# A change to a kernel

A Trainium2 kernel in Tile. Each change is traced through the code before it is run; then its result is given, and at the end why.

## The inputs

From the reference program:

~~~python
D_MODEL = 1024
BATCH = 1
SEQ = 512
DEPTH = 2
HEAD_DIM = 64
N_Q_HEADS = 8
N_KV_HEADS = 2
GQA_GROUP = N_Q_HEADS // N_KV_HEADS
WINDOW = 128
ROPE_THETA = 10000.0
RET_HEADS = 4
RET_QK_DIM = 128
RET_V_DIM = 2 * RET_QK_DIM
RET_CHUNK = 128
RET_THETA = 10000.0
D_FF = 4 * D_MODEL
EPS = 1e-6
ATT_Q = N_Q_HEADS * HEAD_DIM
ATT_KV = N_KV_HEADS * HEAD_DIM
RET_QK = RET_HEADS * RET_QK_DIM
RET_V = RET_HEADS * RET_V_DIM
SPLIT_SIZES = (ATT_Q, ATT_KV, ATT_KV, RET_QK, RET_QK, RET_V, RET_V, D_MODEL, D_MODEL)
W_IN = sum(SPLIT_SIZES)
SPLIT_POINTS = tuple(int(v) for v in np.cumsum(SPLIT_SIZES)[:-1])
kernel_name = "hybrid_swa_sink_retention_gated"
_drawn_inputs = setup_inputs
def setup_inputs(seed: int = 0) -> dict:
    key = jax.random.key(seed)
    ks = jax.random.split(key, 12)
    f32 = jnp.float32
    def nrm(k, shape, fan_in):
        return jax.random.normal(k, shape, f32) * (fan_in ** -0.5)
    return {
        "x": jax.random.normal(ks[0], (BATCH, SEQ, D_MODEL), f32),
        "g_mix": 1.0 + 0.05 * jax.random.normal(ks[1], (DEPTH, D_MODEL), f32),
        "w_in": nrm(ks[2], (DEPTH, D_MODEL, W_IN), D_MODEL),
        "sinks": 0.5 * jax.random.normal(ks[3], (DEPTH, N_Q_HEADS), f32),
        "w_a": nrm(ks[4], (DEPTH, ATT_Q, D_MODEL), ATT_Q),
        "w_b": nrm(ks[5], (DEPTH, RET_V, D_MODEL), RET_V),
        "w_out": nrm(ks[6], (DEPTH, D_MODEL, D_MODEL), D_MODEL),
        "g_mlp": 1.0 + 0.05 * jax.random.normal(ks[7], (DEPTH, D_MODEL), f32),
        "w_up": nrm(ks[8], (DEPTH, D_MODEL, D_FF), D_MODEL),
        "w_down": nrm(ks[9], (DEPTH, D_FF, D_MODEL), D_FF),
        "g_final": 1.0 + 0.05 * jax.random.normal(ks[10], (D_MODEL,), f32),
    }
def setup_inputs(seed=0):
    import zlib
    import numpy as np
    out = dict(_drawn_inputs(seed))
    spreads = {}
    factors = {'sinks': 7.584}
    for name, (base, spread) in spreads.items():
        noise = np.random.default_rng([zlib.crc32(name.encode()), seed]).standard_normal(out[name].shape)
        drawn = base * np.exp(spread * noise) if base else spread * noise
        out[name] = __import__('jax').numpy.asarray(drawn.astype(out[name].dtype))
    for name, factor in factors.items():
        out[name] = (out[name] * factor).astype(out[name].dtype)
    return out
~~~

## The kernel

This version passes the check below. Parts that the changes do not touch are left out, as marked.

~~~python
from contextlib import ExitStack
from functools import partial
import numpy as np
import concourse.bass as bass
import concourse.tile as tile
from concourse import mybir
from concourse._compat import with_exitstack
from concourse.masks import make_identity
F32 = mybir.dt.float32
F32R = mybir.dt.float32r
AF = mybir.ActivationFunctionType
ALU = mybir.AluOpType
# ... lines 13 to 16 left out
D = 1024
KD = D // P
DEPTH = 2
# ... lines 20 to 47 left out
PARKED = (("w_b", 0), ("w_b", 2), ("w_out", 6), ("w_up", 4), ("w_up", 6))
VALUES = (("w_in", 22), ("sum", 0), ("sum", 1), ("w_in", 24), ("sum", 2), ("sum", 3), ("w_in", 32))
H = T // 2
CROSSED = (0, 1, 4, 5, 2, 3, 6, 7)
def unit_order(last):
    def plain(name, *at):
        return [(name, i) for i in range(*at)]
    def pairs(src, *firsts):
        return [("pair", j, part, src) for j in firsts for part in range(4)]
    if last:
        order = plain("w_in", 22) + plain("w_a", 4)
        order += [("value", block, u) for block in range(len(VALUES)) for u in range(2)]
        order += plain("w_in", 26, 30) + plain("w_in", 34, 46)
    else:
        order = plain("w_in", 26) + plain("w_a", 4) + plain("w_in", 26, 46)
    order += pairs("w_b", 0, 2) + plain("w_b", 4, 8)
    order += plain("w_out", 2) + pairs("w_out", 2, 4, 6)
    for what, q, i in mlp_sequence():
        if what == "first":
            order += plain("w_up", 4)
        elif what == "pair":
            order += pairs("w_up", 8 * q + 2 * i)
        elif what == "down":
# ... lines 71 to 74 left out
def mlp_sequence():
    seq = [("first", 0, 0), ("pair", 0, 2), ("pair", 0, 3)]
    for q in range(3):
        for i in range(4):
            seq += [("down", q, i), ("pair", q + 1, i)]
    return seq + [("last", 3, 0)]
def wide(chunk):
    return FIRST_WIDE <= chunk < LAST_WIDE
# ... lines 83 to 103 left out
def decoder(ctx, tc, xT, x_first, w_in, w_a, w_b, w_out, w_up, w_down, tables, decay, band, triangles, g_last, out):
    nc = tc.nc
    weights = {"w_in": w_in, "w_a": w_a, "w_b": w_b, "w_out": w_out, "w_up": w_up, "w_down": w_down}
    const = ctx.enter_context(tc.tile_pool(name="const", bufs=1))
    wpool = ctx.enter_context(tc.tile_pool(name="wpool", bufs=3))
    tmp = ctx.enter_context(tc.tile_pool(name="tmp", bufs=6))
# ... lines 110 to 115 left out
    def temp(name="t"):
        return tmp.tile([P, T], F32, tag="t", name=name)
    def big(name, dtype=F32):
        return tmp.tile([P, 2, T], dtype, tag="big", name=name, bufs=7)
    def bank(pool, name):
        return pool.tile([P, T], F32, tag=pool.name, name=name)
    n_gain, n_sink = 2 * DEPTH * KD, DEPTH * N_Q
    little_x = const.tile([P, P + KD * T], F32, name="x")
# ... lines 124 to 128 left out
    slots = Slots([const.tile([P, 4, T], F32R, name=f"r{i}") for i in range(14)])
    spill, aside = (dram.tile([P, KD, T], F32, name=n) for n in ("spill", "aside"))
# ... lines 131 to 137 left out
        return wpool.tile([P, UNIT], F32, tag="raw", name="raw")
# ... lines 139 to 143 left out
    def load_until(n):
        while state["loaded"] < min(n, len(order)):
            i = state["loaded"]
            layer, name, j = order[i][:3]
            if name == "pair":
                load_part(i)
            elif name == "value":
# ... lines 151 to 160 left out
    AHEAD_VALUES = tuple(("w_in", k) for k in range(KD // 2))
    park = {at: dram.tile([P, 4, T], F32, name="park_%s_%d" % at) for at in PARKED + AHEAD_VALUES}
    def is_parked(i):
        return order[i][1] == "pair" and (order[i][4], order[i][2]) in park
    def load_part(i):
        layer, _, j, part, src = order[i]
        one, two = (weights[src][layer, j + a] for a in range(2))
# ... lines 168 to 179 left out
        elif part == 1:
            raws[i] = big("raw2").rearrange("p a t -> p (a t)")
            nc.sync.dma_start(raws[i][:, RIGHT], one[:, RIGHT])
    def load_value(i):
        layer, _, block, u = order[i]
        name, n = VALUES[block]
        raws[i] = raw_tile()
        if name == "w_in":
            nc.sync.dma_start(raws[i], w_in[layer, n + u])
        else:
            for j, side in enumerate((LEFT, RIGHT)):
                nc.sync.dma_start(raws[i][:, side], park["w_in", 2 * u + j][:, n, :])
    def raws_ahead(layer, src, j):
        two = [big("ahead").rearrange("p a t -> p (a t)") for _ in range(2)]
        if src == "w_in":
            at = (LEFT, RIGHT)[j % 2]
            for side, one, other in ((LEFT, 22, 32), (RIGHT, 24, 30)):
                nc.sync.dma_start(two[0][:, side], w_in[layer, one + j // 2][:, at])
                nc.sync.dma_start(two[1][:, side], w_in[layer, other + j // 2][:, at])
# ... lines 199 to 202 left out
    def sums_ahead(src, j, two):
        w1, w2 = two
        s1 = temp("ahead1")
        nc.vector.tensor_tensor(s1, w2[:, RIGHT], w2[:, LEFT], ALU.add)
# ... lines 207 to 211 left out
    def add_part(i):
        part = order[i][3]
        if part == 0:
            w2 = raws[i + 3]
            nc.vector.tensor_tensor(raws[i][:, RIGHT], w2[:, RIGHT], w2[:, LEFT], ALU.add)
        elif part == 1:
            w1 = raws[i - 1]
            nc.vector.tensor_tensor(raws[i][:, LEFT], w1[:, RIGHT], w1[:, LEFT], ALU.subtract)
        elif part == 2:
            raws[i] = big("raw3").rearrange("p a t -> p (a t)")
# ... lines 222 to 224 left out
    def split_until(n):
        while state["split"] < min(n, len(order)):
            i = state["split"]
            load_until(i + 3)
            paired = order[i][1] == "pair"
# ... lines 230 to 240 left out
                    wpool.tile([P, UNIT + P], F32R, tag=n, name=n)[:, a : a + UNIT] for n, a in zip(("hi", "lo"), first)
                )
            for at in (LEFT,) if paired and order[i][3] == 3 else halves(i):
                if i == 0 and at.start == 0:
                    nc.vector.tensor_copy(hi[:, at], raw[:, at])
                else:
                    nc.scalar.activation(hi[:, at], raw[:, at], AF.Copy)
# ... lines 248 to 263 left out
    nc.scalar.activation(eps, f32(ones)[:, 0:1], AF.Copy, scale=EPS)
    warm = bank(ps_aux, "warm")
    for _ in range(WARM):
# ... lines 267 to 284 left out
    def split(hi, lo, src, scale=None):
        if scale is None:
            nc.scalar.activation(hi, src, AF.Copy)
            nc.vector.tensor_tensor(lo, src, f32(hi), ALU.subtract)
        else:
            nc.scalar.activation(hi, src, AF.Copy, scale=scale)
            nc.vector.scalar_tensor_tensor(lo, src, scale, f32(hi), ALU.mult, ALU.subtract)
    xs, x_homes = [], []
    def new_input():
        x_homes[:] = [slots.four() for _ in range(KD // 2)]
        xs[:] = [(x_homes[k // 2][0][:, k % 2, :], x_homes[k // 2][0][:, 2 + k % 2, :]) for k in range(KD)]
# ... lines 296 to 313 left out
    def chunk(name, layer, moving, evacuate, rate=1.0):
        hi, lo = unit(name, layer)
        n = len(moving)
        ps = bank(ps_mm, "mm")
        pairs = [((hi[:, k * P : (k + 1) * P], lo[:, k * P : (k + 1) * P]), moving[k]) for k in range(n)]
        advance(rate)
        products(ps, pairs[: n // 2], True, False)
        advance(rate)
        products(ps, pairs[n // 2 :], False, True)
        evacuate(ps)
    def group(name, layer, moving, evacuates, meanwhile=None):
        banks = [bank(ps_mm, "mm") for _ in range(4)]
        for u in range(4):
            hi, lo = unit(name, layer)
            for j in range(2):
                k = 2 * u + j
                for c, ps in enumerate(banks):
                    cols = slice(j * T + c * P, j * T + (c + 1) * P)
                    products(ps, [((hi[:, cols], lo[:, cols]), moving[k])], k == 0, k == KD - 1)
# ... lines 333 to 338 left out
    def two_chunks(name, layer, moving, evacuates, meanwhile=None):
        banks = [bank(ps_mm, "mm") for _ in range(2)]
        for u in range(2):
            hi, lo = unit(name, layer)
            for j in range(4):
                k = 4 * u + j
                for c, ps in enumerate(banks):
                    cols = slice((2 * j + c) * P, (2 * j + c + 1) * P)
                    products(ps, [((hi[:, cols], lo[:, cols]), moving[k])], k == 0, k == KD - 1)
# ... lines 348 to 352 left out
    def square_sum(acc, src, first):
        if first:
            nc.scalar.activation(acc, src, AF.Square)
        else:
            sq = temp("sq")
            nc.scalar.activation(sq, src, AF.Square)
            nc.vector.tensor_tensor(acc, acc, sq, ALU.add)
    def sum_parts(acc, folded=True):
        sh = tmp.tile([P, T], F32R, tag="sh", name="sh", bufs=1)
        if folded:
            upper, lower = slice(0, P // 2), slice(P // 2, P)
            rest = temp("rest")[upper, :]
            nc.scalar.activation(rest, acc[lower, :], AF.Copy)
            nc.vector.tensor_tensor(rest, rest, acc[upper, :], ALU.add)
# ... lines 367 to 371 left out
    def inverse_rms_apart(both, n, dest):
# ... lines 373 to 375 left out
        own = temp("own")[:, :P]
# ... lines 377 to 383 left out
    def inverse_rms_halved(both, n, dest):
# ... lines 385 to 387 left out
        own = temp("own")[:, : T // 2]
# ... lines 389 to 392 left out
        for rows, cols in sides:
            for there, _ in sides:
                nc.scalar.activation(dest[there, cols], own[rows, :], AF.Copy)
# ... lines 396 to 402 left out
    def scaled_input(k, which):
        split(*xs[k], x[:, k, :], gain[:, which * KD + k : which * KD + k + 1])
    def squared_input(k, which):
        if k == 0:
            acc_of[which] = tmp.tile([P, T], F32, tag="acc", name="acc", bufs=1)
# ... lines 408 to 417 left out
    def turns(f):
        four = x[:, 4 * f : 4 * f + 4, :]
        two = []
        def turn(n):
            if f:
                two[:] = two[1:] or [both[:, i, :] for both in [big("turned")] for i in range(2)]
            new = two[0] if f else temp("turned")
# ... lines 425 to 431 left out
    def end(layer, uT):
        homes.extend(slots.four()[0] for _ in range(4))
        gains = [temp("gains") for _ in range(2)]
        for f in range(2):
            nc.sync.dma_start(gains[f], g_last[:, f * T : (f + 1) * T])
        two = [big("x0") for _ in range(2)]
        x0 = [two[b // 2][:, b % 2, :] for b in range(NB)]
        sums = [small.tile([P, 8], F32, tag="st", name="st") for _ in range(NB)]
# ... lines 440 to 449 left out
        banks = [bank(ps_mm, "mm") for _ in range(NB)]
        for u in range(4):
            weights = unit("w_down", layer)
            split_until(state["next"] + 2 + u)
            for j in range(2):
                k = 2 * u + j
                for b, ps in enumerate(banks):
                    multiply(ps, k, b, weights, k == 0, k == KD - 1)
        steps = [(b, at) for b in range(NB) for at in ((slice(0, T),) if b < NB - 1 else (slice(0, H), slice(H, T)))]
        def seeded(b, at):
            ps = bank(ps_mm, "mm")[:, : at.stop - at.start]
            nc.scalar.activation(by_rows(ps), by_tokens(1, b)[:, at.start // P : at.stop // P, :], AF.Copy)
            return ps
        units = [unit("w_down", layer) for _ in range(4)]
        ahead = seeded(*steps[0])
        for b, ps in enumerate(banks):
            so_far = sums[b][:, 0:1]
            nc.vector.tensor_tensor(by_rows(x0[b]), by_tokens(0, b), by_rows(ps), ALU.add)
            nc.scalar.activation(temp("sq"), x0[b], AF.Square, accum_out=so_far)
            nc.vector.tensor_scalar(so_far, so_far, 1.0 / D, EPS, ALU.mult, ALU.add)
            nc.vector.tensor_tensor(x0[b], x0[b], gains[0], ALU.mult)
        for i, (b, at) in enumerate(steps):
            ps = ahead
            if i + 1 < len(steps):
                ahead = seeded(*steps[i + 1])
            for k in range(KD):
# ... lines 476 to 478 left out
            nc.scalar.activation(temp("sq")[:, at], ps, AF.Square, accum_out=more)
            if at.start == 0:
                o = temp("o")
            nc.vector.tensor_tensor(o[:, at], ps, gains[1][:, at], ALU.mult)
            if at.stop < T:
                nc.vector.scalar_tensor_tensor(so_far, more, 1.0 / D, so_far, ALU.mult, ALU.add)
# ... lines 485 to 489 left out
            nc.scalar.activation(x0[b][:, first], x0[b][:, first], AF.Copy, scale=more)
# ... lines 491 to 494 left out
    to_load, to_sum = [(0, *at) for at in PARKED], []
    def load_ahead():
        if to_load:
            to_sum.append((*to_load[0][1:], raws_ahead(*to_load.pop(0))))
    def sum_ahead():
        if to_sum:
            with tc.issue_after(last_low[0]):
                sums_ahead(*to_sum.pop(0))
    def ahead():
        sum_ahead()
        load_ahead()
    def layer_body(layer):
        last_layer = layer == DEPTH - 1
# ... lines 508 to 515 left out
        def sum_input(by_form, b, ks):
            (b11, b12), (b21, b22) = ((t[:, :, :H], t[:, :, H:]) for t in b)
            f = [big("sums").rearrange("p a (b t) -> p (a b) t", t=H) for _ in range(2)]
# ... lines 519 to 528 left out
        def scaled_pair(ks, which):
            b = [big("xg") for _ in range(2)]
            for part, g in ((0, ks), (1, ks + 4)):
                for i in range(2):
                    col = which * KD + g + i
                    nc.scalar.activation(b[part][:, i, :], x[:, g + i, :], AF.Copy, scale=gain[:, col : col + 1])
# ... lines 535 to 541 left out
        def narrow_pair(pool, step, form, block, put):
# ... lines 543 to 547 left out
            b, a, e = (bank(pool, "mm")[:, :H] for _ in range(3))
            eu, z = temp("eu"), big("z")
            part = unit("pair", layer)
            multiply(a, part, True, block(0, 0))
            ins = nc.scalar.activation(b, a, AF.Copy).ins
            step(ins)
            multiply(e, part, False, form(0))
            ins = nc.scalar.activation(eu[:, :H], e, AF.Copy).ins
            step(ins)
            part = unit("pair", layer)
            multiply(b, part, True, form(1), False)
            ins = nc.scalar.activation(eu[:, H:], b, AF.Copy).ins
# ... lines 560 to 562 left out
            part = unit("pair", layer)
            multiply(b, part, True, form(2), False)
            ins = nc.vector.tensor_tensor(z[:, 1, SECOND], b, eu[:, :H], ALU.add).ins
            step(ins)
            multiply(e, part, False, block(1, 1), False)
            ins = nc.vector.tensor_tensor(z[:, 0, SECOND], e, eu[:, H:], ALU.add).ins
            step(ins)
            part = unit("pair", layer)
# ... lines 571 to 574 left out
        def scaled_tables(i):
            raw, t = big("rawtab"), big("tab")
# ... lines 577 to 579 left out
        def rotate(ps, tabs, early=False):
            a, b = temp("rot"), temp("rot2")
            nc.scalar.activation(b[0:64, :], ps[64:128, :], AF.Copy)
            nc.scalar.activation(b[64:128, :], ps[0:64, :], AF.Copy)
            if early:
                nc.scalar.activation(a, ps, AF.Copy)
            nc.vector.tensor_tensor(a, a if early else ps, tabs[0], ALU.mult)
            nc.vector.tensor_tensor(b, b, tabs[1], ALU.mult)
            nc.vector.tensor_tensor(a, a, b, ALU.add)
            return a
        q_t = [slots.four() for _ in range(2)]
# ... lines 591 to 598 left out
        def stats():
            rms_mix.finish()
            attn_tabs.extend(scaled_tables(0))
        def squares():
            for k in range(KD):
# ... lines 604 to 607 left out
        def rstd_columns():
            for b in range(NB):
                own = temp("sm")[:, :P]
                nc.vector.tensor_tensor_reduce(
                    own, rstd()[:, b * P : (b + 1) * P], ident, 1.0, 0.0, ALU.mult, ALU.add, rcol[:, b : b + 1]
# ... lines 613 to 617 left out
        def put_k(ps):
            r = rotate(ps, attn_tabs, layer == 0)
            lo = big("klo")[:, 0, :]
            for g in range(N_KV):
                nc.scalar.activation(kh[g], r, AF.Copy)
# ... lines 623 to 626 left out
        def put_v(ps):
            r = big("v")[:, 0, :]
            if layer == 0:
                nc.scalar.activation(r, ps, AF.Copy)
            nc.vector.tensor_tensor(r, r if layer == 0 else ps, rstd(), ALU.mult)
            v_box.append(r)
        def turn_v():
# ... lines 634 to 637 left out
            for g in range(N_KV):
# ... lines 639 to 643 left out
                nc.scalar.activation(high[:, :, own], src, AF.Copy)
        qlo = []
        def put_q(c):
            def put(ps):
                r = rotate(ps, attn_tabs, layer == 0 and c < 2)
                if c % 2 == 0:
                    qlo[:] = [big("qlo")]
                lo = qlo[0][:, c % 2, :]
                for g in range(N_KV):
                    nc.scalar.activation(q_s[g][:, c, :], r, AF.Copy)
# ... lines 654 to 657 left out
        all_of(group(
            "w_in",
            layer,
            xs,
# ... lines 662 to 664 left out
        chunk("w_in", layer, xs, put_q(2))
        chunk("w_in", layer, xs, put_q(3))
        turn_v()
        a_t = [slots.four() for _ in range(2)]
        a_h, a_l = a_t[0][0], a_t[1][0]
        def attention():
            p_t = [slots.four() for _ in range(2)]
# ... lines 672 to 692 left out
            def weighted(n):
                at = slice(n * P, (n + 1) * P)
                both = big("whole")
                rest, whole = both[:, 0, :], both[:, 1, :]
                for g in range(N_KV):
# ... lines 698 to 706 left out
                    nc.scalar.activation(rest[own, :], po[other, :], AF.Copy)
                    nc.vector.tensor_tensor(whole[own, :], po[own, :], rest[own, :], ALU.add)
                split(a_h[:, :, at], a_l[:, :, at], whole.rearrange("p (c q) -> p c q", q=P))
            for n in range(NB):
# ... lines 711 to 713 left out
                for c in range(4):
# ... lines 715 to 725 left out
                    if c % 2 == 0:
                        two = big("sm")
                    sm = two[:, c % 2, :]
                    if n == 0:
                        low = temp("low")[:, : 2 * P].rearrange("p (g k) -> p g k", g=2)
                        own = mask[:, P:].unsqueeze(1).broadcast_to([P, 2, P])
                        four = ps.rearrange("p (g a k) -> p g a k", g=2, a=2)
                        nc.vector.tensor_tensor(low, four[:, :, 1, :], own, ALU.add)
# ... lines 734 to 736 left out
                    for g in range(N_KV):
                        nc.vector.tensor_tensor_reduce(
# ... lines 739 to 743 left out
                            ALU.add,
# ... lines 745 to 753 left out
                    nc.vector.tensor_tensor(rc, su, es, ALU.add)
                    nc.vector.reciprocal(rc, rc)
                    if n > 0:
                        nc.vector.tensor_tensor(s3[:, :, :P], s3[:, :, :P], s3[:, :, P:], ALU.add)
# ... lines 758 to 772 left out
            weighted(NB - 1)
            for t in q_t + p_t:
                slots.give(*t[1])
            slots.give(*k_s, *v_s)
        last_exp = []
        background.append(attention())
        def gate(dest):
            def put(ps):
                nc.vector.tensor_tensor(dest, ps, rstd(), ALU.mult)
                nc.scalar.activation(dest, dest, AF.Sigmoid)
            return put
        mixed = [x[:, c, :] for c in range(KD)]
        def put_gate(c):
            def put(ps):
                nc.vector.tensor_tensor(mixed[c], ps, rstd(), ALU.mult)
            return put
        for c in range(KD):
            chunk("w_in", layer, xs, put_gate(c), PACE)
        rq, rk = {}, {}
        ret_tabs = []
        def put_ret(box, h):
            def put(ps):
                if not ret_tabs:
                    ret_tabs.extend(scaled_tables(1))
                hi, lo = slots.one(), slots.one()
                split(view(hi), view(lo), rotate(ps, ret_tabs))
                box[h] = (hi, lo)
            return put
        def qk(h, rate=1.0, between=lambda: None):
            chunk("w_in", layer, xs, put_ret(rk, h), rate)
            between()
            chunk("w_in", layer, xs, put_ret(rq, h), rate)
        rv = {}
        def values(pair, between=lambda: None):
            banks = [bank(ps_mm, "rv") for _ in range(NB)]
            for u in range(4):
                hi, lo = unit("w_in", layer)
                for j in range(2):
                    k = 2 * u + j
                    cols = slice(j * T, (j + 1) * T)
                    for b, ps in enumerate(banks):
                        at = slice(b * P, (b + 1) * P)
                        products(
                            ps, [(tuple(m[:, at] for m in xs[k]), (hi[:, cols], lo[:, cols]))], k == 0, k == KD - 1
                        )
                    advance()
                if u == 0:
                    between()
            for b, ps in enumerate(banks):
                hi, lo = slots.one(), slots.one()
                split(view(hi), view(lo), ps, rcol[:, b : b + 1])
                rv[pair, b] = (hi, lo)
        def raw_forms(by_form, ks):
            b = [big("xr") for _ in range(2)]
            for part, g in ((0, ks), (1, ks + 4)):
                nc.sync.dma_start(b[part], spill[:, g : g + 2, :])
                for i in range(2):
                    col = g_mix * KD + g + i
                    nc.scalar.activation(b[part][:, i, :], b[part][:, i, :], AF.Copy, scale=gain[:, col : col + 1])
            sum_input(by_form, b, ks)
        def all_values(form):
            a, (e, b) = [bank(ps_aux, "rv") for _ in range(2)], [[bank(p, "rv") for p in (q, ps_mm)] for q in (ps_aux, ps_mm)]
            eu, bu = big("eu"), big("bu")
            def keep_values(pair, n, src):
                hi, lo = slots.one(), slots.one()
                split(view(hi), view(lo), src, rcol[:, n : n + 1])
                rv[pair, n] = (hi, lo)
            def multiply(two, moving, start):
                for u in range(2):
                    hi, lo = unit("value", layer)
                    for i in range(2):
                        k, cols = 2 * u + i, slice(i * T, (i + 1) * T)
                        for j, ps in enumerate(two):
                            m = moving[k][:, :, j * P : (j + 1) * P]
                            pair = ((m[:, 0, :], m[:, 1, :]), (hi[:, cols], lo[:, cols]))
                            products(ps, [pair], start and k == 0, k == 3, not start)
            def add_up(pair, two, kept):
                for j in range(2):
                    nc.vector.tensor_tensor(kept[:, j, :], two[j], kept[:, j, :], ALU.add)
                    keep_values(pair, 2 + j, kept[:, j, :])
# ... lines 853 to 869 stand in the diff
            for j in range(2):
                keep_values(1, j, b[j])
        rg, rg_next, rg_tiles = {}, {}, {}
        def put_rg(i):
            def put(ps):
                if i % 2 == 0:
                    two = rg_tiles[i // 2] = big("z")
                    rg[i], rg_next[i + 1] = two[:, 0, :], two[:, 1, :]
                else:
                    rg[i] = rg_next.pop(i)
                nc.vector.tensor_tensor(rg[i], ps, rstd(), ALU.mult)
                if i >= 4:
                    silu(i)
            return put
        def silu(i):
            nc.scalar.activation(rg[i], rg[i], AF.Silu)
        ret = {}
        def at(both, part, j):
            if j == NB - 1:
                return view(both[0][2])[:, T // 2 + part * P : T // 2 + (part + 1) * P]
            return view(both[part][j])[:, : T - j * P]
        class Head:
            def __init__(self, h):
                self.h = h
            def scores(self, js):
                h = self.h
                if js[0] == 0:
                    self.dm = tmp.tile([P, T], F32, tag="acc", name="dm", bufs=1)
                    nc.sync.dma_start(self.dm, decay[:, h, :])
                    self.s = [[slots.one() for _ in range(3)] for _ in range(2)]
                (qh_, ql_), (kh_, kl_) = ([view(s) for s in box[h]] for box in (rq, rk))
                for j in js:
                    n = T - j * P
                    ps = bank(ps_aux, "ret")
                    rows = slice(j * P, (j + 1) * P)
                    s = temp("s")
                    (tile_h, at_h), (tile_l, at_l) = rq[h]
                    if j == NB - 1 and tile_h is tile_l and at_l > at_h:
                        both = tile_h[:, at_h : at_l + 1 : at_l - at_h, j * P :]
                        nc.tensor.matmul(ps[:, : 2 * P], kh_[:, rows], both, start=True, stop=True)
                        nc.tensor.matmul(
                            ps[:, :P], kl_[:, rows], qh_[:, j * P :], start=False, stop=True, skip_group_check=True
                        )
                        nc.scalar.activation(s[:, :P], ps[:, P : 2 * P], AF.Copy)
                        nc.vector.tensor_tensor(s[:, :P], s[:, :P], ps[:, :P], ALU.add)
                        nc.vector.tensor_tensor(s[:, :P], s[:, :P], self.dm[:, :P], ALU.mult)
                    else:
                        pairs = [((kh_[:, rows], kl_[:, rows]), (qh_[:, j * P :], ql_[:, j * P :]))]
                        products(ps[:, :n], pairs, True, True)
                        nc.vector.tensor_tensor(s[:, :n], ps[:, :n], self.dm[:, :n], ALU.mult)
                    split(at(self.s, 0, j), at(self.s, 1, j), s[:, :n])
                if js[-1] == NB - 1:
                    slots.give(*rq.pop(h), *rk.pop(h))
                    self.rr, self.sq = [], []
            def outputs(self, e):
                h = self.h
                ps = bank(ps_aux, "r")
                cols = slice((h % 2) * RET_V + e * P, (h % 2) * RET_V + (e + 1) * P)
                for j in range(NB):
                    vhi, vlo = (view(s) for s in rv[h // 2, j])
                    parts = [at(self.s, part, j) for part in range(2)]
                    if j < NB - 1:
                        products(ps[:, j * P :], [((vhi[:, cols], vlo[:, cols]), parts)], j == 0, j == NB - 2)
# ... lines 933 to 936 left out
                if e == 0:
                    self.both = big("rr")
                r = self.both[:, e, :]
                nc.scalar.activation(r, ps, AF.Copy)
                for a in range(2):
                    nc.vector.tensor_tensor(r[:, T - P :], r[:, T - P :], last[:, a * P : (a + 1) * P], ALU.add)
                q = temp("sq")
                nc.scalar.activation(q, r, AF.Square)
                self.rr.append(r)
                self.sq.append(q)
                if e == 1:
                    slots.give(*self.s[0], *self.s[1])
                    if h % 2:
                        for j in range(NB):
                            slots.give(*rv.pop((h // 2, j)))
                    nc.vector.tensor_tensor(q, self.sq[0], q, ALU.add)
                    self.parts = sum_parts(q)
            def norm(self):
                self.inv = temp("inv")
                (inverse_rms if self.h == 3 else inverse_rms_apart)(self.parts, RET_V, self.inv)
            def finish(self):
                h = self.h
                for e in range(2):
                    z = rg.pop(2 * h + e)
                    nc.vector.tensor_tensor(z, z, self.inv, ALU.mult)
                    nc.vector.tensor_tensor(z, self.rr[e], z, ALU.mult)
                    hi, lo = slots.one(), slots.one()
                    split(view(hi), view(lo), z)
                    ret[2 * h + e] = (hi, lo)
        def retention(pair):
            two = [Head(2 * pair), Head(2 * pair + 1)]
            for head in two:
                for js in ((0, 1), (2, 3)):
                    head.scores(js)
                    yield
            two[0].outputs(0)
            yield
            two[0].outputs(1)
            yield
            two[1].outputs(0)
            yield
            yield
            two[0].norm()
            yield
            two[1].outputs(1)
            yield
            yield
            yield
            two[1].norm()
            yield
            yield
            while 4 * pair + 3 not in rg:
                yield
            for head in two:
                head.finish()
                yield
            for i in (pair, pair + 2):
                homes_r[i] = forms_home()
                by_form_r[i] = homes_r[i][1]
            sum_input(by_form_r, [rg_tiles[2 * pair], rg_tiles[2 * pair + 1]], 2 * pair)
        homes_r, by_form_r = [None] * 4, [None] * 4
        qk(0, PACE)
        for i in range(4):
            chunk("w_in", layer, xs, put_rg(i), PACE)
        load_ahead()
        load_ahead()
        drain()
        rstd_columns()
        with tc.issue_after(last_exp[0]):
            for hs in (slice(0, T // 2), slice(T // 2, T)):
                nc.scalar.activation(x[:, :, hs], x[:, :, hs], AF.Sigmoid)
            for i in range(4):
                silu(i)
# ... lines 1010 to 1018 stand in the diff
        aT = [(a_h[:, c, :], a_l[:, c, :]) for c in range(4)]
        for u in range(4):
            hi, lo = unit("w_a", layer)
            for j in range(2):
                c = 2 * u + j
                ps = bank(ps_mm, "mm")
                pairs = []
                for k in range(4):
                    cols = slice(k * 256 + j * P, k * 256 + (j + 1) * P)
# ... lines 1028 to 1035 stand in the diff
            all_values(form_of(by_form_v))
# ... lines 1037 to 1044 stand in the diff
            qk(3)
            values(1)
# ... lines 1047 to 1053 stand in the diff
                if c % 2 == 0:
                    fresh[:] = [big("gb")]
                gate(fresh[0][:, c % 2, :])(ps)
                if c % 2:
# ... lines 1058 to 1064 stand in the diff
            c = len(gates)
            two = big("gate")
            nc.sync.dma_start(two, aside[:, c : c + 2, :])
            gate_tiles.append(two)
            gates.extend(two[:, j, :] for j in range(2))
        ms = {}
        def split_mixed(c, m):
            hi, lo = slots.one(), slots.one()
            split(view(hi), view(lo), m)
            ms[CROSSED[c]] = (hi, lo)
        def put_mixed(c):
            def put(ps):
                m = gates[c]
                nc.vector.tensor_tensor(m, ps, m, ALU.mult)
                nc.vector.tensor_tensor(m, m, mixed[CROSSED[c]], ALU.add)
                split_mixed(c, m)
            return put
        rT = [tuple(view(s) for s in ret[k]) for k in range(KD)]
        delayed = []
        def delayed_step():
            turn = iter(range(6))
            def step(ins):
                now = next(turn)
                if now in (2, 4) and delayed:
                    with tc.issue_after(ins):
                        delayed.pop(0)()
            return step
        def mixed_pair(c):
            gate_tile()
            two, own = gate_tiles[c // 2], CROSSED[c]
            def put(i, at, src, z):
                return nc.vector.tensor_tensor(two[:, i, at], two[:, i, at], src, ALU.mult)
            narrow_pair(ps_aux if c == 0 else ps_mm, delayed_step(), form_of(by_form_r), block_r, put)
            nc.vector.tensor_tensor(two, two, x[:, own : own + 2, :], ALU.add)
            delayed.extend(partial(split_mixed, c + i, gates[c + i]) for i in range(2))
        def block_r(half, tokens):
            at = slice(tokens * H, tokens * H + H)
            return [tuple(m[:, at] for m in rT[CROSSED[k]]) for k in range(4 * half, 4 * half + 4)]
        for c in (0, 2):
            mixed_pair(c)
        all_of(delayed)
        delayed.clear()
        for t, _ in homes_r:
            slots.give(*t[1])
        homes_m = [forms_home(), None, forms_home(), None]
        by_form_m = [h and h[1] for h in homes_m]
        sum_input(by_form_m, gate_tiles[:2], 0)
        for c in range(4, KD):
            if c % 2 == 0:
                gate_tile()
            chunk("w_b", layer, rT, put_mixed(c))
        for k in range(KD):
            slots.give(*ret.pop(k))
        homes_m[1::2] = [forms_home() for _ in range(2)]
        by_form_m[:] = [h[1] for h in homes_m]
        sum_input(by_form_m, gate_tiles[2:], 2)
        source = xT if layer == 0 else spill
        for c in range(KD):
            nc.sync.dma_start(x[:, c, :], source[:, c, :])
# ... lines 1124 to 1127 left out
        def put_x(c):
            def put(ps):
                nc.vector.tensor_tensor(x[:, c, :], x[:, c, :], ps, ALU.add)
                delayed.append(partial(next_input, c))
            return put
        def add_to_x(c):
            def put(i, at, src, z):
                own = x[:, c + i, at] if isinstance(i, int) else x[:, c : c + 2, at]
                return nc.vector.tensor_tensor(own, own, src, ALU.add)
            return put
        mT = [tuple(view(s) for s in ms[k]) for k in range(KD)]
# ... lines 1139 to 1142 left out
        for c in range(2, KD, 2):
            pool = ps_mm if c == 4 else ps_aux
            narrow_pair(pool, delayed_step(), form_of(by_form_m), block_m, add_to_x(c))
            delayed.extend(partial(next_input, c + i) for i in range(2))
        all_of(delayed)
        for k in range(KD):
            slots.give(*ms.pop(k))
        for t, _ in homes_m:
# ... lines 1151 to 1156 left out
        homes_x = [forms_home() for _ in range(4)]
        by_form = [h[1] for h in homes_x]
        form = form_of(by_form)
        up = [[] for _ in range(4)]
        up_slots = [[] for _ in range(4)]
        def put_up(ps):
            t = temp("up")
# ... lines 1164 to 1168 left out
            up_slots[0].extend((hi, lo))
        def up_home():
# ... lines 1171 to 1173 left out
            return big("uhi", F32R), big("ulo", F32R), []
        def wide_pair(first, close, pool, step):
# ... lines 1176 to 1183 left out
            def join(dest, ps):
                side = temp("side")[:, :H]
                nc.scalar.activation(side, ps[:, H:], AF.Copy)
                nc.vector.tensor_tensor(dest, ps[:, :H], side, ALU.add)
            def join_copied(dest, ps, u):
                nc.vector.tensor_tensor(u[:, :H], u[:, :H], u[:, H:], ALU.add)
                nc.vector.tensor_tensor(u[:, :H], u[:, :H], ps[:, H:], ALU.add)
                nc.vector.tensor_tensor(dest, ps[:, :H], u[:, :H], ALU.add)
            b, a, e = (bank(pool, "mm") for _ in range(3))
            eu, bu, z = temp("eu"), temp("bu"), big("z")
            part = unit("pair", layer)
            multiply(a, part, True, block(0, 0))
            if first:
                nc.tensor.matmul(b, part[0][:, :P], xs[0][0], start=True, stop=True)
            ins = nc.vector.tensor_copy(b, a).ins if close else nc.scalar.activation(b, a, AF.Copy).ins
            step(ins)
            multiply(e, part, False, form(0))
            ins = nc.scalar.activation(eu, e, AF.Copy).ins
            step(ins)
            part = unit("pair", layer)
            multiply(b, part, True, form(1), False)
            ins = nc.scalar.activation(bu, b, AF.Copy).ins
            step(ins)
            multiply(a, part, False, block(1, 0), False)
            join(z[:, 0, :H], a)
            step(ins)
            part = unit("pair", layer)
            multiply(b, part, True, form(2), False)
            join_copied(z[:, 1, H:], b, eu)
            step(ins)
            multiply(e, part, False, block(1, 1), False)
            join_copied(z[:, 0, H:], e, bu)
            step(ins)
            part = unit("pair", layer)
            multiply(b, part, True, form(3), False)
            for half in (1, 0):
                at = slice(half * H, half * H + H)
                if half == 0:
                    join(z[:, 1, at], b)
                factor = rms_mlp.value[:, at].unsqueeze(1).broadcast_to([P, 2, H])
                nc.vector.scalar_tensor_tensor(z[:, :, at], z[:, :, at], 0.0, factor, ALU.max, ALU.mult)
            return z
        def pair(q, i, late):
            c = 8 * q + 2 * i
            pool = ps_aux if i % 2 == 0 else ps_mm
            turn = iter(range(7))
            def step(ins):
                now = next(turn)
                while late and now == BETWEEN[4 - len(late)]:
                    with tc.issue_after(ins), tc.issue_after(last_low[0]):
                        late.pop(0)()
            z = wide_pair(c == FIRST_WIDE + 2, i == 0 and q > 1, pool, step) if wide(c) else narrow_pair(pool, step, form, block, positive)
            all_of(late)
            late.clear()
            hi, lo, own = up_home()
            for i in range(2):
                nc.scalar.activation(z[:, i, :], z[:, i, :], AF.Square)
                split(hi[:, i, :], lo[:, i, :], z[:, i, :])
                up[q].append((hi[:, i, :], lo[:, i, :]))
            up_slots[q].extend(own)
        def put_down(c, last=False):
            def put(ps):
                nc.vector.tensor_tensor(x[:, c, :], x[:, c, :], ps, ALU.add)
                if last:
                    scaled_input(c, g_mix + 2)
                    squared_input(c, g_mix + 2)
                    nc.sync.dma_start(spill[:, c, :], x[:, c, :])
            return put
        def first_hooks():
            def at1():
                rms_mlp.finish()
                sum_input(by_form, scaled_pair(2, g_mlp), 2)
# ... lines 1256 to 1262 stand in the diff
            elif what == "pair":
                pair(q, i, late)
                if (q, i) == (3, 3):
                    old_input()
                    for t, _ in homes_x:
                        slots.give(*t[1])
            elif what == "down":
                if (layer, q, i) == (DEPTH - 1, 2, 2):
                    turning = turns(0)
# ... lines 1272 to 1281 stand in the diff
                new_input()
                load_ahead()
# ... lines 1284 to 1290 stand in the diff
    split_until(1)
    for u in (2, 3):
        for k in (2 * u - 3, 2 * u - 2):
            scaled_input(k, 0)
        split_until(u)
    for k in range(5, KD):
        scaled_input(k, 0)
    for layer in range(DEPTH):
        layer_body(layer)
def _by_chunk(w, cols):
    return w[:, cols].reshape(-1, P, len(cols)).transpose(1, 0, 2)
def _units_group(w, cols):
    t = _by_chunk(w, cols)
    return [t[:, 2 * u : 2 * u + 2].reshape(P, UNIT) for u in range(4)]
def _units_twos(w):
    units = []
    for i in range(0, w.shape[1], 2 * P):
        t = _by_chunk(w, np.arange(i, i + 2 * P))
        units += [t[:, 4 * u : 4 * u + 4].reshape(P, UNIT) for u in range(2)]
    return units
def _units_chunks(w, cols):
    n = UNIT // (w.shape[0] // P)
    return [_by_chunk(w, cols[i : i + n]).reshape(P, UNIT) for i in range(0, len(cols), n)]
def _w_in_units(w):
    r = np.arange
    heads_q = [
        np.concatenate([O_Q + (4 * g + c) * HEAD_DIM + 32 * s + r(32) for s in range(2) for g in range(2)])
        for c in range(4)
    ]
    head_k = np.concatenate([O_K + g * HEAD_DIM + 32 * s + r(32) for s in range(2) for g in range(2)])
    head_v = O_V + r(P)
    def pairs(o, h):
        return np.concatenate([o + h * RET_QK + 2 * r(64) + s for s in range(2)])
    def qk(h):
        return _units_chunks(w, pairs(O_RK, h)) + _units_chunks(w, pairs(O_RQ, h))
    units = _units_group(w, np.concatenate([head_k, head_v, heads_q[0], heads_q[1]]))
    units += _units_chunks(w, heads_q[2]) + _units_chunks(w, heads_q[3])
    units += _units_chunks(w, O_GA + r(D))
    units += qk(0)
    units += _units_chunks(w, O_RG + r(T))
    units += qk(1)
    units += _units_group(w, O_RV + r(T))
    units += qk(2) + qk(3)
    units += _units_group(w, O_RV + T + r(T))
    units += _units_chunks(w, O_RG + T + r(T))
    units += _units_chunks(w, O_GB + _crossed(r(D)))
    return units
def _crossed(cols):
    return cols.reshape(KD, P)[list(CROSSED)].reshape(-1)
def _swapped(u):
    return np.concatenate([u[:, UNIT // 2 :], u[:, : UNIT // 2]], 1)
def _out_units(w):
    r = np.arange
    units = _units_twos(w[_crossed(r(D))][:, : 2 * P])
    return units + [_swapped(u) if i % 2 else u for i, u in enumerate(_units_chunks(w, 2 * P + r(D - 2 * P)))]
def _ret_units(w):
    cols = _crossed(np.arange(D))
    paired = _units_chunks(w[cols], cols[:T])
# ... lines 1349 to 1354 left out
def _down_units(w, last):
    units = []
    for q in range(4):
# ... lines 1358 to 1360 left out
        elif last:
# ... lines 1362 to 1386 left out
    before = np.arange(P)[None, :] < np.arange(P)[:, None]
    triangles = np.concatenate([before, ~before], 1).astype(np.uint8)
    return rotary, decay, band, triangles
def _laid_out(x, g_mix, w_in, sinks, w_a, w_b, w_out, g_mlp, w_up, w_down, g_final):
# ... lines 1391 to 1393 left out
    g_mix, w_in, g_mlp, w_up = (m[:, turned] for m in (g_mix, w_in, g_mlp, w_up))
# ... lines 1395 to 1401 left out
    xT = np.ascontiguousarray(x[0].T.reshape(KD, P, T).transpose(1, 0, 2))
    gains = gains.reshape(-1, P).T
    sinks = np.broadcast_to(sinks[:, heads].reshape(1, -1), (P, DEPTH * N_Q))
    return {
        "xT": xT,
        "x_first": np.concatenate([sinks, gains, xT[:, 0, :]], 1),
        "w_in": _stack(w_in, _w_in_units),
# ... lines 1409 to 1434 left out
~~~

## The check

Each version is built for the chip and then run in the instruction-level simulator with its race detector on. The run must end, and the outputs must be finite and agree with the reference within bounds. A version can fail by a data race, a semaphore race, a deadlock, NaN or inf, wrong values, a read of memory that it has not written, or a refusal by the build. The simulator fills memory that was never written with NaN and refuses most reads of bytes that still belong to an earlier tile. Tile gives a tile its slot at its first write; tiles of one tag take their slots in the order in which the code first writes them, while other ready work may be reordered; a deadlock over slots is found when the kernel is built.

## Change 1, to the kernel above

~~~diff
--- before.py
+++ after.py
@@ -853,17 +853,20 @@
             multiply(a, block(0, 0), True)
             for j in range(2):
                 nc.scalar.activation(b[j], a[j], AF.Copy)
+            ahead()
             multiply(e, form(0), True)
             for j in range(2):
                 nc.scalar.activation(eu[:, j, :], e[j], AF.Copy)
             multiply(b, form(1), False)
             for j in range(2):
                 nc.scalar.activation(bu[:, j, :], b[j], AF.Copy)
+            ahead()
             multiply(a, block(1, 0), False)
             for j in range(2):
                 keep_values(0, j, a[j])
             multiply(b, form(2), False)
             add_up(1, b, eu)
+            ahead()
             multiply(e, block(1, 1), False)
             add_up(0, e, bu)
             multiply(b, form(3), False)
@@ -1010,9 +1013,7 @@
         if last_layer:
             homes_v = [forms_home() for _ in range(4)]
             by_form_v = [h[1] for h in homes_v]
-            raw_forms(by_form_v, 0)
-            qk(1)
-            raw_forms(by_form_v, 2)
+            qk(1, between=lambda: raw_forms(by_form_v, 0))
         else:
             qk(1, between=ahead)
             values(0, ahead)
@@ -1028,8 +1029,13 @@
                     pairs.append(((hi[:, cols], lo[:, cols]), aT[k]))
                 products(ps, pairs, True, True)
                 nc.vector.tensor_tensor(mixed[c], mixed[c], ps, ALU.mult)
-            if u != 2:
-                ahead()
+            if not last_layer:
+                if u != 2:
+                    ahead()
+            elif u == 0:
+                raw_forms(by_form_v, 2)
+            elif u == 3:
+                load_ahead()
         for t in a_t:
             slots.give(*t[1])
         if last_layer:
@@ -1037,8 +1043,8 @@
             for t, _ in homes_v:
                 slots.give(*t[1])
             background.append(retention(0))
-            qk(2, 1.25)
-            qk(3, 1.25)
+            qk(2, 1.7)
+            qk(3, 1.7)
         else:
             background.append(retention(0))
             qk(2)
@@ -1047,7 +1053,7 @@
             drain()
         background.append(retention(1))
         for i in range(4, 8):
-            chunk("w_in", layer, xs, put_rg(i), 1.25)
+            chunk("w_in", layer, xs, put_rg(i), 1.7 if last_layer else 1.25)
         gates, gate_tiles, fresh = [], [], []
         def put_aside(c):
             def put(ps):
@@ -1058,7 +1064,7 @@
                     nc.sync.dma_start(aside[:, c - 1 : c + 1, :], fresh[0])
             return put
         for c in range(KD):
-            chunk("w_in", layer, xs, put_aside(c), 1.25)
+            chunk("w_in", layer, xs, put_aside(c), 1.7 if last_layer else 1.25)
         drain()
         old_input()
         def gate_tile():
@@ -1256,7 +1262,7 @@
             return {0: lambda: (rms_mlp.prepare(), sum_input(by_form, scaled_pair(0, g_mlp), 0)), 1: at1}
         turning = []
         if not last_layer:
-            to_load.extend((layer + 1, *at) for at in (*PARKED[2:], *PARKED[:2], *AHEAD_VALUES))
+            to_load.extend((layer + 1, *at) for at in (*PARKED[:2], *AHEAD_VALUES, *PARKED[2:]))
         for what, q, i in mlp_sequence():
             if what == "first":
                 late = group("w_up", layer, xs, [put_up] * 4, first_hooks())
@@ -1272,10 +1278,6 @@
                 two_chunks("w_down", layer, up[q], [put_down(2 * i), put_down(2 * i + 1)], turning)
                 if i == 3:
                     slots.give(*up_slots[q])
-                if not last_layer and q == 0:
-                    sum_ahead()
-                    if i < 3:
-                        load_ahead()
             elif layer == DEPTH - 1:
                 end(layer, up[q])
             else:
@@ -1284,7 +1286,7 @@
                 all_of(group("w_down", layer, up[q], [put_down(c, True) for c in range(4)], {0: ahead, 2: ahead}))
                 for c in range(4, KD):
                     chunk("w_down", layer, up[q], put_down(c, True))
-                    ahead()
+                    (ahead if c < KD - 1 else sum_ahead)()
                 slots.give(*up_slots[q])
     new_input()
     scaled_input(0, 0)
~~~

### Trace

1. Hunks in order.
 - `all_values`: three `ahead()` calls are inserted. They touch tag "big" (release by `sums_ahead`, fill by `raws_ahead`), tag "t" (`ahead1`) and the DRAM `park` tiles.
 - Last layer: `raw_forms(by_form_v, 0)` moves inside `qk(1)`; `raw_forms(by_form_v, 2)` leaves that place.
 - `w_a` loop: in the last layer `raw_forms(…, 2)` runs at u = 0 and `load_ahead()` at u = 3, with no `ahead()`.
 - Rates 1.25 become 1.7 in the last layer: only the pace of background generators.
 - `to_load` for layer 1 is reordered: w_b 0, w_b 2, four w_in, then w_out 6, w_up 4, w_up 6.
 - The `q == 0` block of `sum_ahead`/`load_ahead` in layer 0's MLP is removed.
 - The last chunk of layer 0 uses `sum_ahead` only.

2. Which items are still queued when layer 1 begins? In layer 0's last down block: `load_ahead()` loads item 1. The group's two `ahead` calls sum 1, load 2, sum 2, load 3. Chunks c = 4, 5, 6 sum 3, 4, 5 and load 4, 5, 6; c = 7 sums 6. So six of nine are parked: w_b 0, w_b 2 and w_in 0 to 3. Three stay in `to_load`: w_out 6, w_up 4, w_up 6. `to_sum` is empty. In the earlier order all nine were finished here: three by the removed block, six by these calls.

3. Is parked data written before it is read? `load_value` reads `park["w_in", 2 * u + j]`, all four written in layer 0. The w_b parks are written there too. w_out 6, w_up 4 and w_up 6 are summed at the three new `ahead()` calls, long before their pair units in `unit_order(True)`. In program order nothing is read unwritten.

4. What do the two unconditional calls after `put_rg` now do in layer 1? `load_ahead()` twice formerly found an empty list. Now it pops w_out 6 and w_up 4, each through `two = [big("ahead")… for _ in range(2)]`. That is four "big" tiles, filled by DMA, whose readers are in `sums_ahead`. The printed code between here and `all_values` holds no `sum_ahead`: `qk(1, between=lambda: raw_forms(...))`, then the `w_a` loop with `raw_forms` and `load_ahead` only.

5. Which other "big" tiles are live then? `big` has `bufs=7`.
 - `put_rg(0)` and `put_rg(2)` each made a "z"; these are read in `Head.finish`, in `retention(0)`, appended after `all_values`, which needs `rv`. Two slots.
 - `ret_tabs.extend(scaled_tables(1))` ran in `qk(0)`; `rotate(ps, ret_tabs)` reads the "tab" until `qk(3)`. One slot. The lines that fill it are left out, but `raw, t = big("rawtab"), big("tab")` is printed.
 - Four "ahead" tiles.
 Total 2 + 1 + 4 = 7: every slot is taken. The earlier version held 3 at this place, and `raw_forms` needed 2 "xr" plus 2 "sums", exactly 7.

6. Can `raw_forms(by_form_v, 0)` get its tiles? Its first write is `nc.sync.dma_start(b[part], spill[...])` into "xr", needing a slot, and `sum_input` needs two more for "sums". None is free. The only releases that could help are those of the "ahead" tiles by `sums_ahead`, later in the code. Work that is ready may be reordered, so being later is not yet a cycle; each sum's own predecessors must be followed.

7. First sum (w_out 6), at the first `ahead()` in `all_values`. It stands after `multiply(a, block(0, 0), True)` and sits under `tc.issue_after(last_low[0])`, an edge on the Vector engine to a weight split. `multiply(a, …)` uses a block operand rather than a form. Value units 0 and 1 are consumed by then. How far ahead the split runs is in left-out lines, but a split a few units on need not wait for forms. So this sum may be pulled forward, provided left-out lines of `sum_input` write no "t" tile that must come first. Taking that favourable case, it frees two slots. The "xr" pair, next in tag order, takes both. Held again: z 2, tab 1, w_up 4 "ahead" 2, xr 2 = 7.

8. Now "sums" needs two slots while "xr" is still being read. Who can free one? "xr" is an input of `sum_input`, which writes "sums" (`f`) from it, so "xr" cannot leave first. The tab stays until `qk(3)`, whose weight units follow the value units. The two z wait for `retention(0)` and thus `rv`. There remains the w_up 4 pair, released by the second sum.

9. Predecessors of the second sum. It is at the second `ahead()`, after `multiply(e, form(0), True)` and `multiply(b, form(1), False)`. Each `multiply` calls `unit("value", layer)` twice, so six value units, 0 to 5, have been split by then, and `last_low[0]` is the low part of unit 5 or a later one. The hi and lo tiles come from `wpool.tile([P, UNIT + P], F32R, tag=n, ...)` with `bufs=3`. Unit 5's tiles therefore wait for the release of unit 2. Unit 2 is block 1, u = 0, the weights of `multiply(e, form(0), True)`. Its matmuls read form(0).

10. Where does form(0) come from? `form_of(by_form_v)` is in left-out lines, but its data is `by_form_v`, written only by `raw_forms` through `sum_input`, and so after "sums". The circle closes: "sums" waits for the w_up 4 slots; those wait for the second `sums_ahead`; `issue_after` places that behind the low split of unit 5; that split waits for unit 2's slot; unit 2's matmuls wait for form(0); form(0) waits for "sums". No choice of ready work breaks it. The second `raw_forms`, with four more tiles, stands behind as well.

11. Does layer 0 meet the same? There the first five items are loaded at the same two calls, also reaching 7, but `qk(1, between=ahead)` sums one pair before it loads another, and `values(0, ahead)` goes on so. No "xr" comes between. Layer 0 clears.

12. Other places. The new operands of the moved calls are unchanged in shape and engine. The rate 1.7 alters only how often `advance` steps the generators; `while 4 * pair + 3 not in rg: yield` still guards. The removed layer 0 block takes its loads and sums together, leaving no orphaned sum.

13. Weighing: the slot shortage in tag "big" in the last layer is met at build, whatever the order of ready work, through the chain in step 10. No earlier fault was found in layer 0. The residual doubt lies in left-out lines of `sum_input`, `form_of` and the split look-ahead, which could hardly lessen the count. The forecast is a deadlock over slots.

Verdict before the run: it deadlocks (chance of passing: 7 in 100).

### Result

The version deadlocked.

~~~text
DeadlockException: Deadlock detected!
Tile dm_8549 (needed by I-8550, InstDMACopy from kernel.py::901) is waiting for a slot of tag 'acc' of pool 'tmp' (bufs=1); all of that tag's slots are held by dm_8502.
Tile hi_8253 (needed by I-8255, InstActivation from kernel.py::247) is waiting for a slot of tag 'hi' (without tag= or offset=, a tile's tag is its name) of pool 'wpool' (bufs=3); all of that tag's slots are held by hi_8187, hi_8206, hi_8235.
Tile raw_8271 (needed by I-8272, InstDMACopy from kernel.py::191) is waiting for a slot of tag 'raw' (without tag= or offset=, a tile's tag is its name) of pool 'wpool' (bufs=3); all of that tag's slots are held by raw_8203, raw_8233, raw_8251.
Tile sums_7966 (needed by I-7968, InstTensorTensor from kernel.py::523) is waiting for a slot of tag 'big' of pool 'tmp' (bufs=7); all of that tag's slots are held by ahead_7900, ahead_7901, tab_7629, xr_7958, xr_7959, z_7797, z_7862.
If the tiles on a line above must be live at the same time, raise bufs= for their tag or give some of them another tag.
  line 1432, in kernel: with tile.TileContext(nc, schedule_with_timeline_sim=True) as tc:
~~~

## Trying a fix

Steps 4 to 10 found it: `sums_7966` waits on seven 'big' slots, held by step 8's two "ahead", one "tab", two "xr" and two "z"; `hi_8253` matches step 9's blocked split. Layer 1 must skip the two early `load_ahead()` calls and start at u = 3.

~~~diff
--- before.py
+++ after.py
@@ -1002,6 +1002,7 @@
         for i in range(4):
             chunk("w_in", layer, xs, put_rg(i), PACE)
-        load_ahead()
-        load_ahead()
+        if not last_layer:
+            load_ahead()
+            load_ahead()
         drain()
         rstd_columns()
~~~

Layer 1 enters `raw_forms` with three 'big' tiles and adds four: seven. The load at u = 3 follows both calls. In `all_values`, one "ahead" pair, "eu", "bu", two "z" and "tab" again make seven; the first sum must release its pair before "eu" is written, and its split needs no "eu". The three calls there sum all three items. Layer 0 is untouched. Full occupancy and the 1.7 pace, with left-out lines, leave some doubt. Chance of passing: 86 in 100.

The patched version passed the check.

The pass confirms that the guard on the two early `load_ahead()` calls ends the deadlock; the patched version was not run on a chip. It cures the fault, and in layer 1 all three fetches move to later places in the code: w_out 6 to u = 3, and w_up 4 and w_up 6 to the first two `ahead()` calls in `all_values`. "Layer 1 must skip" is too strong: another cure could release both "ahead" pairs before "sums" is written; releasing one is not enough, since the message shows a single pair still held. The fit beside "eu" and "bu" rested partly on left-out lines, and no run tested the other hunks alone.

## Why change 1 failed

The deciding rule comes from the check's text: a tile gets its slot at its first write, and tiles of one tag are first written in code order. A release that depends on a tile still waiting for a slot of that tag closes a circle when no other slot of the tag can come free. Before the change all nine items were parked when layer 1 began, so the two bare `load_ahead()` calls found an empty list.

On a chip. The build stops while the instructions are being ordered, so no program exists and nothing reaches a chip.

The trace in hindsight. The forecast was right. Steps 5 and 8 to 10 decided it. Step 11 is false in "the first five items are loaded at the same two calls": two are, w_b 0 and w_b 2, four tiles, which with two "z" and one "tab" does make 7. The message settles step 7's open case: the first sum did go ahead, since "xr" got its slots. Steps 7 to 10 rested on left-out lines of `sum_input`, `form_of` and the split look-ahead; which "ahead" pair and which weight units are held stays likely. The trace never counted `eu` and `bu`, also "big", which come later; the patched version passed with them.

To carry over. When a change lets prefetches spill into a later phase, recount the tag's live tiles at each load left there, and follow each tile's release through its `issue_after` edge to see whether it depends on the tile that is waiting for the slot.
